# A change to a kernel

A Trainium2 kernel in Tile. Each change is traced through the code before it is run; then its result is given, and at the end why.

## The inputs

From the reference program:

~~~python
D_MODEL = 1024
BATCH = 1
SEQ = 1024
DEPTH = 2
GRID_W = 64
CTX_LEN = 256
N_EVEN = (DEPTH + 1) // 2
N_ODD = DEPTH // 2
EPS = 1e-6
ROPE_BASE = 10000.0
F32 = jnp.float32
S5_WIDTH = D_MODEL // 2
S5_GROUP = 16
S5_GROUPS = S5_WIDTH // S5_GROUP
S5_STATE = 64
MLA_HEADS = 8
MLA_NOPE = 64
MLA_ROPE = 32
MLA_V = 64
MLA_Q_RANK = D_MODEL // 4
MLA_KV_RANK = D_MODEL // 8
ATT_BLOCK = 128
EVEN_SIZES = (S5_WIDTH, MLA_Q_RANK, MLA_KV_RANK, MLA_ROPE)
EVEN_IN = sum(EVEN_SIZES)
EVEN_MIX = S5_WIDTH + MLA_HEADS * MLA_V
RET_HEADS = 4
RET_DK = 128
RET_DV = 128
RET_CHUNK = 128
RET_QK = RET_HEADS * RET_DK
RET_VW = RET_HEADS * RET_DV
RET_DECAY_OFFSETS = (0.0, 0.5)
HG_HEADS = 4
HG_DK = 128
HG_DV = 128
HG_CHUNK = 64
HG_QK = HG_HEADS * HG_DK
HG_VW = HG_HEADS * HG_DV
ODD_SIZES = (RET_QK, RET_QK, RET_VW, RET_VW, HG_QK, HG_QK, HG_QK, HG_VW, HG_VW)
ODD_IN = sum(ODD_SIZES)
ODD_MIX = RET_VW + HG_VW
D_FF = -(-8 * D_MODEL // (3 * 256)) * 256
~~~

The reference program's inputs, by name, type and shape:

~~~text
x: float32 [1, 1024, 1024]
c: float32 [1, 1024]
ctx: float32 [1, 256, 1024]
c_ctx: float32 [1024]
w_mod: float32 [2, 1024, 6144]
b_mod: float32 [2, 6144]
norm1_g: float32 [2, 1024]
norm2_g: float32 [2, 1024]
ffn_w1: float32 [2, 1024, 2816]
ffn_w3: float32 [2, 1024, 2816]
ffn_w2: float32 [2, 2816, 1024]
w_in_even: float32 [1, 1024, 928]
w_out_even: float32 [1, 1024, 1024]
s5_a_re: float32 [1, 2, 32, 64]
s5_a_im: float32 [1, 2, 32, 64]
s5_log_dt: float32 [1, 2, 32]
s5_b_re: float32 [1, 2, 32, 64, 16]
s5_b_im: float32 [1, 2, 32, 64, 16]
s5_c_re: float32 [1, 2, 32, 16, 64]
s5_c_im: float32 [1, 2, 32, 16, 64]
s5_d: float32 [1, 512]
s5_w_glu: float32 [1, 512, 512]
mla_q_norm: float32 [1, 256]
mla_w_uq: float32 [1, 256, 768]
mla_kv_norm: float32 [1, 128]
mla_w_ukv: float32 [1, 128, 1024]
w_in_odd: float32 [1, 1024, 4608]
w_out_odd: float32 [1, 1024, 1024]
ret_gn: float32 [1, 512]
hg_lb_logits: float32 [2, 512]
hg_gn: float32 [1, 512]
final_norm: float32 [1024]
~~~

## The kernel

This version passes the check below. Parts that the changes do not touch are left out, as marked.

~~~python
import itertools
import math
import types
import concourse.bass as bass
import concourse.tile as tile
from concourse import mybir
F32 = mybir.dt.float32
F32R = mybir.dt.float32r
I32 = mybir.dt.int32
AF = mybir.ActivationFunctionType
ALU = mybir.AluOpType
AX = mybir.AxisListType
PSUM = bass.MemoryType.PSUM
DRAM = bass.MemoryType.DRAM
P = 128
D = 1024
KT = D // P
CTX = 256
LAT = 1024
T = CTX + LAT
KS = 1
GROUP = 2000
DFF = 2816
NF = DFF // P
EPS = 1e-6
SEGS = ((0, 256, 1), (256, 512, 0), (768, 512, 0))
# ... lines 27 to 29 left out
NCH = T // 8
def build(tc, a):
    nc = tc.nc
    V, S, G, PE, Q = nc.vector, nc.scalar, nc.gpsimd, nc.tensor, nc.sync
    SC = 96.0 ** -0.5
    def tt(e, out, in0, in1, op):
        return e.tensor_tensor(out=out, in0=in0, in1=in1, op=op)
    def stt(out, in0, scalar, in1, op0, op1):
        return V.scalar_tensor_tensor(out=out, in0=in0, scalar=scalar, in1=in1, op0=op0, op1=op1)
    con = tc.alloc_tile_pool(name="con", bufs=1)
    big = tc.alloc_tile_pool(name="big", bufs=1)
    xpool = [None]
    def xa_tile(shape, dt, name):
        if xpool[0] is not None:
            xpool[0].release()
        xpool[0] = tc.alloc_tile_pool(name="xa_" + name, bufs=1, side="right", reuse_waits="tile")
        return xpool[0].tile(shape, dt, name=name)
    dram = tc.alloc_tile_pool(name="dram", bufs=1, space=DRAM)
    ident = con.tile([P, P], F32, name="ident")
    Q.dma_start(out=ident, in_=a["ident"])
    cols = con.tile([P, 64], F32, name="cols")
    Q.dma_start(out=cols, in_=a["cols"])
# ... lines 52 to 60 left out
    Q.dma_start(out=bmod, in_=a["bmod"])
    mod = con.tile([P, 2, 6, 2, KT], F32, name="mod")
# ... lines 63 to 68 left out
    Q.dma_start(out=cin, in_=a["cin"])
    cst = con.tile([P, KT, 32], F32, name="cst")
    V.memset(cst, 0.0)
    S.activation(out=cst[:, :, 0:2], in_=cin, func=AF.Silu)
# ... lines 73 to 76 left out
    S.activation(out=lb[:, 1:3], in_=lb[:, 1:3], func=AF.Exp)
    tt(V, lb[:, 2], lb[:, 1], lb[:, 2], ALU.add)
    V.reciprocal(out=lb[:, 2], in_=lb[:, 2])
    tt(V, lb[:, 0], lb[:, 1], lb[:, 2], ALU.mult)
    V.tensor_scalar(out=lb[:, 1], in0=lb[:, 0], scalar1=-1.0, scalar2=1.0, op0=ALU.mult, op1=ALU.add)
    def mod_done(l, part, ps, pp):
        sb = con.tile([P, 256], F32, name="modsb", tag="msb")
        S.copy(out=sb, in_=ps)
# ... lines 85 to 95 left out
        ps = []
        for k in range(KT):
            def step(split=False, k=k):
                if not ps:
                    ps.append(pp.tile([P, 256], F32, name="psmod", tag="mod", bufs=1))
                w = next(wp)
                Q.dma_start(out=w, in_=a["w_mod"][l, k * P:(k + 1) * P, part * D:part * D + D])
                def mm():
                    for j in range(4):
                        PE.matmul(ps[0][32 * j:32 * j + 32, :], cst[:, k, :], w[:, j * 256:(j + 1) * 256],
                                  start=(k == 0), stop=(k == KT - 1), tile_position=(0, 32 * j))
                    if k == KT - 1:
                        mod_done(l, part, ps[0], pp)
                if split:
                    return mm
                mm()
            yield step
    def mod_groups(l, raw, pp):
        for part in range(6):
# ... lines 115 to 132 left out
    def rsqrt(out, src, n, scale=1.0):
        v = con.tile([P, 8], F32, name="rsv", tag="rsv", bufs=2)[:, :n]
        V.tensor_scalar(out=v, in0=src, scalar1=scale, scalar2=EPS, op0=ALU.mult, op1=ALU.add)
        tt(G, out, v, nhalf[:, :n], ALU.pow)
    def rstd_col(acc, n, width, pp, tag="aux", bufs=1):
# ... lines 138 to 141 left out
        rs = con.tile([P, 4], F32, name="rs", tag="rs", bufs=3)[:, :n // P]
        rsqrt(rs, pc[:, 0:2 * (n // P):2], n // P)
        return rs
    def rstd_bc(rs, n, pp, tag="aux", bufs=1):
        pr = pp.tile([P, 512], F32, name="prow", tag=tag, bufs=bufs)
# ... lines 147 to 151 left out
    def split(e_hi, hi, lo, src):
        if e_hi is S:
            S.copy(out=hi, in_=src)
        else:
            e_hi.tensor_copy(out=hi, in_=src)
        tt(V, lo, src, hi.bitcast(F32), ALU.subtract)
    def norm_parts(x, pr, l, ps_, pa, hi, lo, wp, seg, tag="sq", bufs=3, width=512):
        t0, n, m = seg
        tms = {}
        def part(i, k):
            sh = mod[:, l, ps_, m, k:k + 1]
            h, g = hi[:, k, t0:t0 + n], lo[:, k, t0:t0 + n]
            if i == 0:
                tms[k] = wp.tile([P, width], F32, name="tm", tag=tag, bufs=bufs)[:, :n]
                stt(tms[k], x[:, k, t0:t0 + n], mod[:, l, pa, m, k:k + 1], pr, ALU.mult, ALU.mult)
                return
            tm = tms[k]
            if i == 1 and k % 2:
                S.activation(out=tm, in_=tm, func=AF.Identity, bias=sh)
                S.copy(out=h, in_=tm)
            elif i == 1:
                S.activation(out=h, in_=tm, func=AF.Identity, bias=sh)
            elif k % 2:
                tt(G, g, tm, h.bitcast(F32), ALU.subtract)
            else:
                stt(g, tm, sh, h.bitcast(F32), ALU.add, ALU.subtract)
        return part
    def norm_apply(x, pr, l, ps_, pa, hi, lo, wp, seg, tag="sq", bufs=2, width=512):
        part = norm_parts(x, pr, l, ps_, pa, hi, lo, wp, seg, tag, bufs, width)
# ... lines 181 to 187 left out
        PE.matmul(ps, wh, xh, start=start, stop=False)
        PE.matmul(ps, wh, xl, start=False, stop=False)
        PE.matmul(ps, wl, xh, start=False, stop=stop)
# ... lines 191 to 193 left out
        return V.tensor_scalar(out=out, in0=in0, scalar1=s1, scalar2=s2, op0=op0, op1=op1)
# ... lines 195 to 220 left out
        are, aim = prm[:, 0], prm[:, 1]
        dt, w1, w2, w3, mag = [new() for _ in range(5)]
# ... lines 223 to 228 left out
        k, r, r2, sn, cs = [new() for _ in range(5)]
# ... lines 230 to 252 left out
        V.reciprocal(out=den, in_=den)
# ... lines 254 to 275 left out
        V.tensor_copy(out=L12[:, 1, 1], in_=pwi[:, 8])
# ... lines 277 to 318 left out
        Q.dma_start(out=m_d[:, d, :, g0:g0 + 4].rearrange("p i g j k -> p i (g j k)"), in_=bm)
# ... lines 320 to 345 left out
        Q.dma_start(out=dk, in_=a["s5_mask"])
# ... lines 347 to 363 left out
    pp = tc.alloc_tile_pool(name="p1", bufs=1, reuse_waits="tile", space=PSUM)
    wp = tc.alloc_tile_pool(name="w1", bufs=1, reuse_waits="tile")
    prm = sa.tile([P, 3, 32], F32, name="prm")
    Q.dma_start(out=prm, in_=a["s5_a"])
# ... lines 368 to 375 left out
        t0, n, m = seg
        Q.dma_start(out=x[:, :, t0:t0 + n], in_=a["xT"][:, :, t0:t0 + n])
    early = wp.tile([P, 5120], F32, name="early", tag="early")
    ring = itertools.cycle([early[:, D * i:D * i + D] for i in range(4)])
    us = itertools.cycle([early[:, 4096 + 512 * i:4608 + 512 * i] for i in range(2)])
    def wev(src, raws=None):
        wh = wp.tile([P, KT, P], F32R, name="wh", tag="wh", bufs=3)
        wl = wp.tile([P, KT, P], F32R, name="wl", tag="wl", bufs=3)
# ... lines 384 to 386 left out
        for i, raw in enumerate(raws):
# ... lines 388 to 394 left out
    def wev_all(src, raws=None):
# ... lines 396 to 399 left out
        def __init__(self, seg):
            self.seg, self.k = seg, 0
            self.acc = xpool[0].tile([P, 512], F32, name="acc", bufs=2)
        def step(self, n):
            t0, w, m = self.seg
            for k in range(self.k, self.k + n):
                src = x[:, k, t0:t0 + w]
                if k == 0:
                    S.activation(out=self.acc[:, :w], in_=src, func=AF.Square)
                else:
                    sq = xpool[0].tile([P, 512], F32, name="sq", bufs=3)
                    S.activation(out=sq[:, :w], in_=src, func=AF.Square)
                    tt(V, self.acc[:, :w], self.acc[:, :w], sq[:, :w], ALU.add)
            self.k += n
        def col(self):
            return rstd_col(self.acc, self.seg[1], 0, pp, "pt")
    def mm_k(ps, w, seg, k):
        t0, n, m = seg
        mm3(ps, w[0][:, k, :], w[1][:, k, :], hh[:, k, t0:t0 + n], hl[:, k, t0:t0 + n], k == 0, k == KT - 1)
    def proj_mm(w, seg):
        ps = pp.tile([P, 512], F32, name="psmm", tag="mm", bufs=3)[:, :seg[1]]
# ... lines 421 to 424 left out
        t0, n, m = seg
        uS = next(us)[:, :n].rearrange("p (s n) -> p s n", s=8)
        S.copy(out=uS.rearrange("p s n -> p n s")[:, :, ::-1], in_=ps.rearrange("p (n s) -> p n s", s=8))
        Q.dma_start(out=u_d[:, i, :, t0 // 8:(t0 + n) // 8].rearrange("s c n -> c s n"), in_=uS)
# ... lines 429 to 431 left out
        for _ in range(n):
# ... lines 433 to 436 left out
        for _ in range(n):
# ... lines 438 to 441 left out
        t0, n, m = seg
# ... lines 443 to 447 left out
        rs = None
# ... lines 449 to 468 left out
        return rs, [(i, ps[i], seg) for i in range(3)]
    with tc.manual_schedule():
        load_x(SEGS[0])
        st = [Stats(seg) for seg in SEGS[:2]]
        st[0].step(8)
        m1, m0 = [list(mod_steps(0, part, ring, pp)) for part in (1, 0)]
        for step in m1[:3]:
            step()
        rs = st[0].col()
        for step in m1[3:6]:
            step()
        pr = rstd_bc(rs, CTX, pp)
        s5p = s5_powers(sa)
        next(s5p)
        for step in m1[6:]:
            step()
        for step in m0[:7]:
# ... lines 486 to 495 left out
        Q.dma_start(out=bcb[:, :, 0:512], in_=a["s5_bc"][:, 0:2].rearrange("p f g k -> p f (g k)"))
        Q.dma_start(out=bcc[:, :, 0:512], in_=a["s5_bc"][:, 2:4].rearrange("p f g k -> p f (g k)"))
# ... lines 498 to 506 left out
        rs, prev = three(w, SEGS[0], pr, [], st[1].col, after0)
        fl(2)
        st.append(Stats(SEGS[2]))
        pr = rstd_bc(rs, 512, pp)
        fm(2)
        rs, prev = three(w, SEGS[1], pr, prev, st[2].col, lambda k: st[2].step(2 if k == 0 else 1 if k < 7 else 0))
        pr = rstd_bc(rs, 512, pp)
        fm(4)
        _, prev = three(w, SEGS[2], pr, prev, None, lambda k: None)
# ... lines 516 to 529 left out
        for _ in range(n):
# ... lines 531 to 533 left out
    def raw():
        return sb.tile([P, KT, P], F32, name="wraw", tag="raw", bufs=3)
# ... lines 536 to 543 left out
        Q.dma_start(out=ug[16 * s:16 * s + 16], in_=u_d[s].rearrange("t (g k) n -> k (t g) n", k=16))
    Q.dma_start(out=ug_d, in_=ug)
    s5q(2)
    def lat_norm(seg):
        t0, n, m = seg
# ... lines 549 to 561 left out
    ws = [wev_all(a["w_even"][4 + i], [raw()]) for i in range(3)]
    for si, seg in enumerate(SEGS):
# ... lines 564 to 569 left out
    Q.dma_start(out=rope, in_=a["rope_m"])
    wkr = wp.tile([P, KT, 2, 64], F32R, name="wkr", tag="wh", bufs=3)
    rw = raw()[:, :, 0:64]
    Q.dma_start(out=rw, in_=a["w_kr"])
    split(S, wkr[:, :, 0], wkr[:, :, 1], rw)
    for (t0, n, m) in SEGS:
        ps = pp.tile([P, 512], F32, name="psmm", tag="mm", bufs=3)
# ... lines 577 to 583 left out
        S.copy(out=kt2[0:64, :n], in_=ps[64:128, :n])
# ... lines 585 to 590 left out
        S.copy(out=kt2[0:32, :n].bitcast(F32R), in_=kt1[0:32, :n])
        tt(V, kt1[0:32, :n], kt1[0:32, :n], kt2[0:32, :n], ALU.subtract)
        Q.dma_start(out=kr_d[0, :, tsl], in_=kt2[0:32, :n])
        Q.dma_start(out=kr_d[1, :, tsl], in_=kt1[0:32, :n])
# ... lines 595 to 599 left out
    for (src, th, tl) in ((a["w_uk"], ukh, ukl), (a["w_uv"], uvh, uvl)):
        rw = t512("wraw")
        Q.dma_start(out=rw, in_=src.rearrange("p h c -> p (h c)"))
# ... lines 603 to 608 left out
        Q.dma_start(out=ml[:, :gn], in_=min_d[:, d, g0:g0 + gn])
# ... lines 610 to 621 left out
    for j, (t0, n, m) in enumerate(SEGS):
# ... lines 623 to 628 left out
    Q.dma_start(out=wq, in_=a["w_uqr"])
# ... lines 630 to 632 left out
        for (t0, n, m) in SEGS:
# ... lines 634 to 662 left out
    def attention(wp, pp):
# ... lines 664 to 672 left out
        wx = [wp.tile([P, D], F32R, name=f"wx{i}") for i in range(4)]
# ... lines 674 to 722 left out
            B.st = wp.tile([P, 4, 4], F32, name="st", bufs=3)
# ... lines 724 to 774 left out
            of = wp.tile([P, 512], F32, name="of", bufs=2)
# ... lines 776 to 841 left out
            pr = pp.tile([P, 512], F32, name="pr", tag="S", bufs=4)[:, :P]
# ... lines 843 to 850 left out
        def y_gelu(i):
            yg.append(wp.tile([P, T], F32, name="yg", tag="pt", bufs=8))
            S.activation(out=yg[i].rearrange("p (n t) -> p t n", t=8), in_=ys[i], func=AF.Gelu_apprx_tanh)
        def y_split(i):
            tag, n = (("kb", 4), ("pt", 8))[i // 2]
            yh.append(wp.tile([P, T], F32R, name="yh", tag=tag, bufs=n))
            yl.append(wp.tile([P, T], F32R, name="yl", tag=tag, bufs=n))
            V.tensor_copy(out=yh[i], in_=yg[i])
            tt(G if i % 2 else V, yl[i], yg[i], yh[i].bitcast(F32), ALU.subtract)
        last = [[(m_unit, 15, "S", 4), (y_load, 2), (y_load, 3), (o_load, 0, 1, 2)], [(r_unit, 3, 4), (y_gelu, 0)],
# ... lines 861 to 866 left out
        slots = [(None, [(q_unit, 0, 1)])]
# ... lines 868 to 888 left out
        slots = slots[::-1]
        n = 0
        while slots or cq or px or pc or pd:
# ... lines 892 to 896 left out
            pair = cq.pop(0) if cq and (n > 5) else None
# ... lines 898 to 946 left out
        return yg, yh, yl, wx, [wp.tile([P, w], F32, name=n, bufs=2)[:, :512] for n, w in (("of", 512), ("mo", 576))]
# ... lines 948 to 955 left out
    flat = []
    with tc.manual_schedule():
        yg, yh, yl, wx, sgs = attention(wp, pp)
# ... lines 959 to 965 left out
    xpool[0] = tc.alloc_tile_pool(name="nrm", bufs=1, side="right", reuse_waits="tile")
# ... lines 967 to 974 left out
    for i in range(4):
# ... lines 976 to 980 left out
        raw = wp.tile([P, 4, P], F32, name="wgr", tag="t2k", bufs=6)
        Q.dma_start(out=raw, in_=a["w_glu"][i])
        wh = wp.tile([P, 4, P], F32R, name="wgh", tag="t2k", bufs=6)
        wl = wp.tile([P, 4, P], F32R, name="wgl", tag="t2k", bufs=6)
# ... lines 985 to 995 left out
    pre = []
    for t0, n, m in HSEGS[0]:
        pre.append(pp.tile([P, 512], F32, name="pso", tag="S", bufs=4))
# ... lines 999 to 1003 left out
    def wunit(src, rp=None):
        raw = rp.tile([P, KT, P], F32, name="fraw", bufs=4) if rp else ww.tile([P, KT, P], F32, name="wraw", tag="wr", bufs=2)
        Q.dma_start(out=raw, in_=src)
        wh = ww.tile([P, KT, P], F32R, name="wh", tag="wh", bufs=2)
        wl = ww.tile([P, KT, P], F32R, name="wl", tag="wl", bufs=2)
# ... lines 1009 to 1013 left out
    class Acc:
        def __init__(self, pool, segs, pre=""):
            self.acc = [pool.tile([P, n], F32, name=f"acc{pre}{i}") for i, (t0, n, m) in enumerate(segs)]
            self.segs, self.rs = segs, [None] * len(segs)
        def add(self, i, xd, d, pool, e=G):
            t0, n, m = self.segs[i]
            src, acc = xd[:, t0:t0 + n], self.acc[i]
            if d == 0:
                S.activation(out=acc, in_=src, func=AF.Square)
            else:
                sq = pool.tile([P, XW], F32, name="sq", tag="pu", bufs=PUB)[:, :n]
                S.activation(out=sq, in_=src, func=AF.Square)
                tt(e, acc, acc, sq, ALU.add)
        def col(self, i, pp):
            self.rs[i] = rstd_col(self.acc[i], self.segs[i][1], 0, pp)
        def bc(self, i, pp):
            return rstd_bc(self.rs[i], self.segs[i][1], pp)
    MIXK = (4, 5, 6, 7, 0, 1, 2, 3)
    def out_proj(l, x, load, w, hi, lo, segs, acc, pool, pp, order, pre=(), late=None, rp=None, save=None):
        ws = [None] * len(pre)
        for d in range(KT):
            done = d < len(pre)
            while len(ws) < min(d + 2, KT):
                ws.append(wunit(w[len(ws)], rp if len(ws) > len(pre) + 1 else None))
            if not done:
                wh, wl = ws[d]
# ... lines 1040 to 1054 left out
    def prep(l, ps_, pa, x, acc, segs, save, pp):
        for i, (t0, n, m) in enumerate(segs):
# ... lines 1057 to 1059 left out
            pr = acc.bc(i, pp)
# ... lines 1061 to 1066 left out
    def combos(x, nh, ops, xs):
        b11, b12 = x[:, 0:4, 0:nh], x[:, 0:4, nh:2 * nh]
        b21, b22 = x[:, 4:8, 0:nh], x[:, 4:8, nh:2 * nh]
# ... lines 1070 to 1090 left out
    class Ffn:
        def __init__(self, l, nh, segs, ops, ring, pool, rpool, pp, fill=lambda raw: iter(())):
            self.l, self.nh, self.segs, self.ops, self.ring, self.pool, self.pp = l, nh, segs, ops, ring, pool, pp
            self.pend, self.rpool, self.tpool = None, rpool, pool
            self.fill = fill(self.raw)
            self.pre = [self.raws("ffn_w1", 0), self.raws("ffn_w3", 0)]
# ... lines 1097 to 1101 left out
        def raw(self, src):
            r = self.rpool.tile([P, KT, P], F32, name="fraw", bufs=4)
            Q.dma_start(out=r if len(src.shape) == 3 else r.rearrange("p k c -> p (k c)"), in_=src)
            return r
        def raws(self, n, j):
            return [self.raw(a[n][self.l, 2 * j + i]) for i in range(2)]
        def wset(self, n, j):
            r1, r2 = self.pre.pop(0) if self.pre else self.raws(n, j)
            a11, a12, a21, a22 = r1[:, 0:4], r1[:, 4:8], r2[:, 0:4], r2[:, 4:8]
            s = [self.pool.tile([P, 4, P], F32, name="fsum", bufs=2) for _ in range(2)]
            w = [self.wsplit(a11)]
            tt(G, s[0], a21, a22, ALU.add)
            w.append(self.wsplit(s[0]))
            tt(G, s[1], s[0], a11, ALU.subtract)
            w.append(self.wsplit(s[1]))
            tt(G, s[0], a12, s[1], ALU.subtract)
            w.append(self.wsplit(s[0]))
            tt(G, a21, a11, a21, ALU.subtract)
            w.append(self.wsplit(a21))
            w.append(self.wsplit(a12))
            w.append(self.wsplit(a22))
            return w
        def ps(self):
            return self.pp.tile([P, 512], F32, name="psf", tag="p", bufs=6)
        def tmp(self):
            return self.tpool.tile([P, XW], F32, name="pu", tag="pu", bufs=PUB)[:, :self.nh]
        def seven(self, w, o, done, order=range(7)):
            nh = self.nh
            A, B, C = [self.ps()[:, :nh] for _ in range(3)]
            def prod(ps, i, start):
                (wh, wl), (xh, xl) = w[i], self.ops[i]
                for k in range(4):
                    mm = [(wh, xh), (wh, xl), (wl, xh)]
                    for j, (u, v) in enumerate(mm):
                        PE.matmul(ps, u[:, k], v[:, k], start=start and k == 0 and j == 0, stop=(k == 3 and j == 2),
                                  skip_group_check=True)
            p1, p5, u2, u3 = [self.tmp() for _ in range(4)]
            def step(i):
                if i == 0:
                    prod(A, 0, True)
                    S.copy(out=p1, in_=A)
                elif i == 1:
                    prod(C, 1, True)
                    S.copy(out=p5, in_=C)
                elif i == 2:
                    prod(B, 2, True)
                    tt(V, u2, p1, B, ALU.add)
                elif i == 3:
                    prod(C, 3, False)
                    tt(V, o[0], u2, C, ALU.add)
                    done(1, o[0])
                elif i == 4:
                    prod(B, 4, False)
                    tt(V, u3, p1, B, ALU.add)
                    tt(G, o[2], u3, p5, ALU.add)
                    done(3, o[2])
                elif i == 5:
                    prod(A, 5, False)
                    done(0, A)
                else:
                    prod(B, 6, False)
                    tt(V, o[1], p1, B, ALU.add)
                    done(2, o[1])
            for i in order:
                step(i)
        def pair(self, j):
            nh = self.nh
            s = self.pool.tile([P, 4, nh], F32, name="s")
            c = self.pool.tile([P, 3, nh], F32, name="c")
            g = [self.pool.tile([P, 4, nh], F32R, name=n) for n in ("gh", "gl")]
            self.seven(self.wset("ffn_w1", j), [s[:, i] for i in (1, 2, 3)],
                       lambda i, v: S.activation(out=s[:, i], in_=v, func=AF.Silu))
            self.w2()
            if 0 < j < NF // 2 - 1:
                next(self.fill, None)
            def gate(i, v):
                tt(G if i and j < NF // 2 - 1 else V, s[:, i], s[:, i], v, ALU.mult)
                split(S, g[0][:, i], g[1][:, i], s[:, i])
            self.seven(self.wset("ffn_w3", j), [c[:, i] for i in range(3)], gate)
            g = [v.rearrange("p (f t) n -> p f (t n)", f=2) for v in g]
            self.pend = j, g
        def w2_load(self):
            j, g = self.pend
            r = [self.raw(a["ffn_w2"][self.l, (2 * j + i) * P:(2 * j + i + 1) * P]) for i in range(2)]
            return [[self.wsplit(r[i][:, 4 * h:4 * h + 4]) for i in range(2)] for h in range(2)]
        def w2_units(self, w, units):
            g, x = self.pend[1], self.x
            ps = [self.ps() for _ in units]
            for f in range(2):
                for u, (i, d) in enumerate(units):
                    t0, n, m = self.p_segs[i]
                    wh, wl = w[d // 4][f]
                    mm3(ps[u][:, :n], wh[:, d % 4], wl[:, d % 4], g[0][:, f, t0:t0 + n], g[1][:, f, t0:t0 + n],
                        f == 0, f == 1)
            for u, (i, d) in enumerate(units):
                t0, n, m = self.p_segs[i]
                xd = x[:, d, t0:t0 + n]
                stt(xd, ps[u][:, :n], mod[:, self.l, 5, m, d:d + 1], xd, ALU.mult, ALU.add)
        def w2(self, first=4):
            if self.pend:
                w = self.w2_load()
                us = [(i, d) for d in range(KT) for i in range(len(self.p_segs))]
                self.w2_units(w, us[:first])
                for u in us[first:]:
                    self.w2_units(w, [u])
            self.pend = None
        def run(self, p, x, mid):
            self.x, self.p_segs = x, self.segs[p]
# ... lines 1210 to 1215 stand in the diff
    def stats(acc, segs, x, pool):
        for d in range(0, KT, 2):
            for d in (d, d + 1):
                for i in range(len(segs)):
                    acc.add(i, x[:, d], d, pool)
            yield
    def mix2(*v):
        return [x for y in zip(*v) for x in y]
    XW, PUB = 384, 5
    x_d = dram.tile([P, KT, T], F32, name="x_d")
    xs_d = dram.tile([2, P, KT, HALF[0]], F32, name="xs_d")
    x = two(HALF[0], 2)
    wf = tc.alloc_tile_pool(name="w5", bufs=1, reuse_waits="tile")
    pp = tc.alloc_tile_pool(name="p5", bufs=1, reuse_waits="tile", space=PSUM)
    opx = wf.tile([P, 7680], F32R, name="opx")
    accs = [Acc(xpool[0], HSEGS[0])]
    fr = tc.alloc_tile_pool(name="fr", bufs=1, side="right", reuse_waits="tile")
    for _ in range(4):
        fr.tile([P, KT, P], F32, name="fraw", bufs=4)
    v = slots([(opx, 0, 7680), (flat[0], 0, 5120), (flat[1], 0, 5120)], 1280, 14)
    ops = [[v[2 * i + j].rearrange("p (k t) -> p k t", k=4) for j in range(2)] for i in range(7)]
    rs = mix2(*[slots([(f, 5120, 10240)], 1024, 5) for f in flat])
    ww = tc.alloc_tile_pool(name="ww", bufs=1, reuse_waits="tile")
    for p in range(2):
        if p:
            accs.append(Acc(xpool[0], HSEGS[p]))
# ... lines 1242 to 1247 left out
        out_proj(0, x[p], load, a["w_oe"], mh[p], ml[p], HSEGS[p], accs[p], ww, pp, OK, () if p else [pre])
        if p == 0:
            for _ in itertools.chain(prep(0, 3, 4, x[0], accs[0], HSEGS[0], xs_d[0], pp), combos(x[0], 320, ops, xs_d[0])):
# ... lines 1251 to 1253 left out
    f = Ffn(0, 320, HSEGS, ops, itertools.cycle(rs), wp, fr, pp,
            lambda raw: mod_groups(1, raw, pp))
    cb = combos(x[1], 320, ops, xs_d[1])
    f.run(0, x[0], itertools.chain([0], prep(0, 3, 4, x[1], accs[1], HSEGS[1], xs_d[1], pp), itertools.islice(cb, 1)))
    next(cb)
    f.w2()
    acc = Acc(xpool[0], HSEGS[0])
    f.run(1, x[1], itertools.chain(stats(acc, HSEGS[0], x[0], wp),
                                   prep(1, 0, 1, x[0], acc, HSEGS[0], x_d[:, :, 0:HALF[0]], pp)))
    hh, hl = halves(HALF[0])
    f.ring = iter(rs[6:])
    w2 = f.w2_load()
    for k in range(KT):
        S.copy(out=hh[0][:, k], in_=x[0][:, k])
        tt(G if k % 2 else V, hl[0][:, k], x[0][:, k], hh[0][:, k].bitcast(F32), ALU.subtract)
    acc = Acc(xpool[0], HSEGS[1])
    with tc.manual_schedule(engines={PE.engine}):
        for i, d in itertools.product(range(2), range(KT)):
            if i or d > 3:
                f.w2_units(w2, [(i, d)])
            elif d == 0:
                f.w2_units(w2, [(0, j) for j in range(4)])
            acc.add(i, x[1][:, d], d, wp, V if i else G)
            if i == 1 and d == 4:
                acc.col(0, pp)
        pr = acc.bc(0, pp)
    norm_apply(x[1], pr, 1, 0, 1, hh[1], hl[1], wp, HSEGS[1][0], "pu", PUB, XW)
# ... lines 1281 to 1285 left out
    ww = tc.alloc_tile_pool(name="ww", bufs=1, reuse_waits="tile")
    with tc.tile_pool(name="w6b", bufs=1, reuse_waits="tile") as wp, tc.tile_pool(name="p6b", bufs=2, reuse_waits="tile", space=PSUM) as pp:
# ... lines 1288 to 1298 left out
        def ev_copy(dst):
            return lambda ps, t0, n: S.copy(out=dst[:, t0 - CTX:t0 - CTX + n], in_=ps)
        def ev_silu(dst):
            return lambda ps, t0, n: S.activation(out=dst[:, t0 - CTX:t0 - CTX + n], in_=ps, func=AF.Silu)
        qr = wp.tile([P, LAT], F32, name="qr", bufs=2)
        sg = wp.tile([P, LAT], F32, name="sg", bufs=2)
        first = [(wunit(a["w_odd"][16]), ev_copy(qr)), (wunit(a["w_odd"][32]), ev_silu(sg))]
# ... lines 1306 to 1356 left out
        def tail(c0, on, gn, sg, tile_i, mix=None):
# ... lines 1358 to 1461 left out
        for h in range(4):
            def ev_rope(dst, sc):
                def ev(ps, t0, n):
# ... lines 1465 to 1469 left out
                    r2 = wp.tile([P, 512], F32, name="r2")
# ... lines 1471 to 1483 left out
            for d in range(2):
                tt(G if d else V, qs[:, d], qT.rearrange("p (c t) -> p c t", c=8),
# ... lines 1486 to 1496 left out
            if h == 3:
                flat = [big.tile([P, KT * T], F32R, name="mix", tag=t) for t in ("H1", "H0")]
# ... lines 1499 to 1501 left out
                pre = [pp.tile([P, 512], F32, name="pso", tag="mm", bufs=2) for _ in range(2)]
                def oproj(d, ks):
                    for k in ks:
                        mm3(pre[d], wo[d][0][:, k], wo[d][1][:, k], mh[0][:, k], ml[0][:, k],
                            k == MIXK[0], k == MIXK[-1])
                todo = list(MIXK[:-1])
                def hook():
                    ready = iter(todo[:])
                    for no, ns in ((0, 0), (0, 2), (1, 2), (1, 1), (1, 1), (1, 1)):
                        for _ in range(no):
                            k = todo.pop(0)
                            for d in range(2):
                                oproj(d, [k])
                        for k in itertools.islice(ready, ns):
                            mix_split(0, k)
                        yield
            def ret_po(c0):
# ... lines 1519 to 1532 left out
                for c in range(4):
                    V.tensor_scalar(out=on[:, c], in0=po[:, c], scalar1=mv[:, c, 0:1], scalar2=rr[:, c:c + 1],
                                    op0=ALU.subtract, op1=ALU.mult)
                return on
            if h < 3:
                for c0 in (0, 4):
                    tail(c0, ret_po(c0), retg[:, h:h + 1], sg, h)
                continue
            with tc.manual_schedule(engines={PE.engine}):
# ... lines 1542 to 1544 left out
                tail(0, on[0], retg[:, h:h + 1], sg, h, mix)
# ... lines 1546 to 1548 left out
                tail(4, on[1], retg[:, h:h + 1], sg, h, mix)
    XW, PUB = 512, 5
    LH = ((0, 512, 0),)
    xpool[0].release()
    hold = tc.alloc_tile_pool(name="hold", bufs=1, side="right", reuse_waits="tile")
    opx = hold.tile([P, 8192], F32R, name="opx")
    for _ in range(4):
        hold.tile([P, KT, P], F32, name="fraw", bufs=4)
    xpool[0] = tc.alloc_tile_pool(name="x8", bufs=1, side="right", reuse_waits="tile")
    x = [xpool[0].tile([P, KT, 512], F32, name=f"x{i}") for i in range(2)]
    wp = tc.alloc_tile_pool(name="w8", bufs=1, reuse_waits="tile")
    pp = tc.alloc_tile_pool(name="p8", bufs=1, reuse_waits="tile", space=PSUM)
    for tag in ("room", "aux"):
        pp.tile([P, 512], F32, name="room", tag=tag)
    part = lambda t, i: t[:, 2048 * i:2048 * i + 2048]
    pairs = [(part(opx, 0), part(opx, 1)), (part(flat[0], 0), part(flat[1], 0)), (part(flat[0], 1), part(flat[1], 1)),
             (part(flat[0], 4), part(flat[1], 4)), (part(flat[0], 2), part(flat[1], 2)), (part(opx, 2), part(opx, 3)),
             (part(flat[0], 3), part(flat[1], 3))]
    ops = [[v.rearrange("p (k t) -> p k t", k=4) for v in hl_] for hl_ in pairs]
    def mix_b():
        mix_load(1)
        for k in MIXK[:-1]:
            mix_split(1, k)
    kk = [slice(0, 2), slice(2, 4)]
    def cut(i, src):
        for k in kk:
            split(S, ops[i][0][:, k], ops[i][1][:, k], src[:, k])
# ... lines 1576 to 1607 stand in the diff
    cut(3, b22)
    sub(b12, b21, b12)
    cut(4, b11)
# ... lines 1611 to 1631 stand in the diff
    for t in range(2):
# ... lines 1633 to 1683 stand in the diff
            if k > 4:
                tt(G, xk, xk, prs, ALU.mult)
                S.activation(out=xk, in_=xk, func=AF.Copy, scale=fng[:, k:k + 1])
            else:
# ... lines 1688 to 1729 stand in the diff
    hold.release()
    finish(con, big, dram)
def finish(*pools):
    for p in reversed(pools):
        p.release()
def _rope(dim):
    import numpy as np
    rows = LAT // 64
    r, col = np.meshgrid(np.arange(rows, dtype=np.float32), np.arange(64, dtype=np.float32), indexing="ij")
    quarter = dim // 4
    inv = np.float32(10000.0) ** (-np.arange(quarter, dtype=np.float32) / np.float32(quarter))
    ang = np.concatenate([r.reshape(-1, 1) * inv, col.reshape(-1, 1) * inv], axis=-1).astype(np.float32)
    return np.cos(ang).T.astype(np.float32), np.sin(ang).T.astype(np.float32)
def _constants():
    import numpy as np
    f = np.float32
    c = {"ident": np.eye(P, dtype=f)}
    co, si = _rope(32)
    tab = np.zeros((P, 2, LAT), f)
    cc = np.repeat(co, 2, axis=0)
    ss = np.repeat(si, 2, axis=0)
    ss[0::2] *= -1
    tab[:, 0] = np.tile(cc, (4, 1))
    tab[:, 1] = np.tile(ss, (4, 1))
    c["rope_m"] = tab
    co, si = _rope(128)
    c["rope_r"] = np.ascontiguousarray(np.stack([np.concatenate([co, co]), np.concatenate([si, -si])], 1))
# ... lines 1757 to 1779 left out
def _lay(inp):
# ... lines 1781 to 1784 left out
    def units(w, M=P):
        K, N = w.shape
# ... lines 1787 to 1803 left out
    wr = np.stack([wq[..., 64:], wq[..., 64 + sw]], 3).reshape(2, P, 2, 4, 2, 32)
    o["w_uqr"] = wr.transpose(1, 2, 4, 0, 3, 5).reshape(P, 4, 2, P)
# ... lines 1806 to 1811 left out
    for n in ("ffn_w1", "ffn_w3"):
        o[n] = np.stack([units(w) for w in g[n]])
    o["ffn_w2"] = g["ffn_w2"]
# ... lines 1815 to 1842 left out
~~~

## The check

Each version is built for the chip and then run in the instruction-level simulator with its race detector on. The run must end, and the outputs must be finite and agree with the reference within bounds. A version can fail by a data race, a semaphore race, a deadlock, NaN or inf, wrong values, a read of memory that it has not written, or a refusal by the build. The simulator fills memory that was never written with NaN and refuses most reads of bytes that still belong to an earlier tile. Tile gives a tile its slot at its first write; tiles of one tag take their slots in the order in which the code first writes them, while other ready work may be reordered; a deadlock over slots is found when the kernel is built. The race detector takes semaphore waits and drains, with what follows from them, as order. Queue order serves between TensorE's matmuls and transposes, except in the row-tile case below; on another engine it does not order a compute instruction's write after an earlier compute instruction's read, whatever the distance. It also counts as data races, when nothing orders them, two engines on one PSUM bank and 32-partition quadrant, reads included; two matmuls from different row tiles of one tiling mode into one bank and quadrant; and two Pool instructions in which different Q7 cores both read or both write the same 16 partitions, the cores being counted from each operand's start partition. A wait on an engine's compute instruction covers its earlier compute instructions. Most reads of SBUF or PSUM bytes last written under another tensor's name are refused, padding included.

## Change 1, to the kernel above

~~~diff
--- before.py
+++ after.py
@@ -1210,6 +1210,167 @@
             for j in range(NF // 2):
                 self.pair(j)
                 next(mid, None)
+    class WSet:
+        def __init__(self, f, n, j):
+            self.f, self.s = f, []
+            self.r = f.pre.pop(0) if f.pre else [f.raw(a[n][f.l, 2 * j + i]) for i in range(2)]
+            self.w = {}
+        def get(self, i):
+            if i not in self.w:
+                r1, r2 = self.r
+                a11, a12, a21, a22 = r1[:, 0:4], r1[:, 4:8], r2[:, 0:4], r2[:, 4:8]
+                if i == 1:
+                    src = self.f.fsum()
+                    tt(G, src, a21, a22, ALU.add)
+                    self.s.append(src)
+                elif i == 2:
+                    src = self.f.fsum()
+                    tt(G, src, self.s[0], a11, ALU.subtract)
+                    self.s.append(src)
+                elif i == 3:
+                    src = self.s[0]
+                    tt(G, src, a12, self.s[1], ALU.subtract)
+                elif i == 4:
+                    src = a21
+                    tt(G, src, a11, a21, ALU.subtract)
+                else:
+                    src = {0: a11, 5: a12, 6: a22}[i]
+                o = next(self.f.ring)
+                o = [o[:, 512 * i:512 * i + 512].rearrange("p (k c) -> p k c", c=P) for i in range(2)]
+                split(S, o[0], o[1], src)
+                self.w[i] = o
+            return self.w[i]
+    class Gate:
+        def __init__(self, l, nh, ops, ring, raw):
+            self.l, self.nh, self.ops, self.ring, self.rawt = l, nh, ops, ring, raw
+            self.pre = []
+            self.pre = [[self.raw(a[n][l, i]) for i in range(2)] for n in ("ffn_w1", "ffn_w3")]
+        def pools(self, spool, tpool, pp):
+            self.spool, self.tpool, self.pp = spool, tpool, pp
+        def raw(self, src):
+            r = self.rawt()
+            Q.dma_start(out=r if len(src.shape) == 3 else r.rearrange("p k c -> p (k c)"), in_=src)
+            return r
+        def fsum(self):
+            return self.spool.tile([P, 4, P], F32, name="fsum", bufs=2)
+        def wset(self, n, j):
+            return WSet(self, n, j)
+        def seven(self, w, o, done):
+            nh, st = self.nh, {}
+            def ps(n):
+                if n not in st:
+                    st[n] = self.pp.tile([P, 512], F32, name="psf", tag="p", bufs=6)[:, :nh]
+                return st[n]
+            def tmp(n):
+                st[n] = self.spool.tile([P, nh], F32, name="pu", bufs=3)
+                return st[n]
+            def prod(n, i, start):
+                (wh, wl), (xh, xl) = w.get(i), self.ops[i]
+                for k in range(4):
+                    for j, (u, v) in enumerate([(wh, xh), (wh, xl), (wl, xh)]):
+                        PE.matmul(ps(n), u[:, k], v[:, k], start=start and k == 0 and j == 0, stop=(k == 3 and j == 2),
+                                  skip_group_check=True)
+                return st[n]
+            def step(i):
+                if i == 0:
+                    v = prod("A", 0, True)
+                    S.copy(out=tmp("p1"), in_=v)
+                elif i == 1:
+                    v = prod("C", 1, True)
+                    S.copy(out=tmp("p5"), in_=v)
+                elif i == 2:
+                    tt(V, o[0], st["p1"], prod("B", 2, True), ALU.add)
+                elif i == 3:
+                    tt(V, o[0], o[0], prod("C", 3, False), ALU.add)
+                    done(1, o[0])
+                elif i == 4:
+                    tt(V, o[2], st["p1"], prod("B", 4, False), ALU.add)
+                    tt(G, o[2], o[2], st["p5"], ALU.add)
+                    done(3, o[2])
+                elif i == 5:
+                    done(0, prod("A", 5, False))
+                else:
+                    tt(V, o[1], st["p1"], prod("B", 6, False), ALU.add)
+                    done(2, o[1])
+            return step
+        def pair(self, j, store, head=None, mid=None):
+            nh, have = self.nh, set()
+            s = self.spool.tile([P, 4, nh], F32, name="s", bufs=1)
+            b11, b12, b21, b22 = [s[:, n] for n in range(4)]
+            c = []
+            def gate(i, v):
+                tt(V, s[:, i], s[:, i], v, ALU.mult)
+                have.add(i)
+                if i == 3:
+                    store(3, b22)
+                if i in (1, 3) and {1, 3} <= have:
+                    tt(G, c[3], b22, b12, ALU.subtract)
+                    store(4, c[3])
+                if i == 0:
+                    store(0, b11)
+                if i < 2 or i == 3:
+                    if {0, 1, 3} <= have:
+                        tt(G, b12, b12, b11, ALU.subtract)
+                        store(1, b12)
+                        tt(G, c[4], c[3], b11, ALU.add)
+                        store(2, c[4])
+                else:
+                    store(5, b21)
+                    tt(G, c[3], b21, c[4], ALU.subtract)
+                    store(6, c[3])
+            def silu(i, v):
+                S.activation(out=s[:, i], in_=v, func=AF.Silu)
+            args = ([s[:, i] for i in (1, 2, 3)], silu), (c, gate)
+            st = [self.seven(w, *v) for w, v in zip(head, args)] if head else []
+            for t in st:
+                t(0)
+                t(5)
+            if head:
+                yield
+            ct = self.tpool.tile([P, 5, nh], F32, name="c")
+            c.extend(ct[:, i] for i in range(5))
+            for n, v in zip(("ffn_w1", "ffn_w3"), args):
+                w = None if head else self.wset(n, j)
+                t = st.pop(0) if head else self.seven(w, *v)
+                for i in range(0 if head else 7):
+                    w.get(i)
+                for i in (1, 2, 3, 4, 6) if head else range(7):
+                    t(i)
+                if mid and n == "ffn_w1":
+                    mid()
+            yield
+    W2_ORDER = (0, 5, 1, 3, 2, 4, 6)
+    def w2_op(l, i, j, raw, fsum, slot, t_d):
+        wh, wl = slot[:, 0:512], slot[:, 512:1024]
+        w = a["ffn_w2"][l, 2 * j * P:(2 * j + 2) * P].rearrange("(f p) c -> p f c", p=P)
+        if i == 2:
+            Q.dma_start(out=wl.bitcast(F32), in_=t_d[1, j])
+            split(S, wh, wl, wl.bitcast(F32))
+            return wh, wl
+        r = raw().rearrange("p (f k) c -> p f (k c)", f=2)
+        if i in (0, 5, 6):
+            q, c = {0: (0, 0), 5: (1, 0), 6: (1, 512)}[i]
+            Q.dma_start(out=r[:, 0], in_=w[:, q, c:c + 512])
+            src = r[:, 0]
+        elif i == 1:
+            src = fsum()
+            Q.dma_start(out=r, in_=w[:, :, 512:])
+            tt(G, src, r[:, 0], r[:, 1], ALU.add)
+            Q.dma_start(out=t_d[0, j], in_=src)
+        elif i == 4:
+            src = fsum()
+            Q.dma_start(out=r.rearrange("p f c -> p (f c)"), in_=w[:, 0])
+            tt(G, src, r[:, 0], r[:, 1], ALU.subtract)
+        else:
+            src, s = raw().rearrange("p (f k) c -> p f (k c)", f=2)[:, 0], fsum()
+            Q.dma_start(out=r[:, 1], in_=t_d[0, j])
+            Q.dma_start(out=r[:, 0], in_=w[:, 0, 0:512])
+            Q.dma_start(out=src, in_=w[:, 1, 0:512])
+            tt(G, s, r[:, 1], r[:, 0], ALU.subtract)
+            Q.dma_start(out=t_d[1, j], in_=s)
+            tt(G, src, src, s, ALU.subtract)
+        split(S, wh, wl, src)
+        return wh, wl
     def slots(parts, n, c):
         v = [t[:, i:i + n] for t, t0, t1 in parts for i in range(t0, t1 - n + 1, n)]
         return v[:c]
@@ -1576,32 +1737,48 @@
     def sub(out, in0, in1):
         for e, k in zip((V, G), kk):
             tt(e, out[:, k], in0[:, k], in1[:, k], ALU.subtract)
-    def normed(p, acc):
-        acc.col(0, pp)
-        pr = acc.bc(0, pp)
-        for k in range(KT):
+    def normed(p, pr, ks):
+        for k in ks:
             h = x[p][:, k]
             stt(h, h, mod[:, 1, 4, 0, k:k + 1], pr, ALU.mult, ALU.mult)
             S.activation(out=h, in_=h, func=AF.Identity, bias=mod[:, 1, 3, 0, k:k + 1])
     b11, b12, b21, b22 = x[0][:, 0:4], x[1][:, 0:4], x[0][:, 4:8], x[1][:, 4:8]
+    g_d = dram.tile([7, NF // 2, P, 512], F32, name="g_d")
+    fraw = lambda: hold.tile([P, KT, P], F32, name="fraw", bufs=4)
+    slots8 = []
+    first = [part(flat[i], 4)[:, c:c + 1024] for i in range(2) for c in (0, 1024)]
     for p in range(2):
         acc = Acc(hold, LH)
         out_proj(1, x[p], lambda d: Q.dma_start(out=x[p][:, d], in_=x_d[:, d, 512 * p:512 * p + 512]),
                  a["w_oo"], mh[p], ml[p], LH, acc, wp, pp, MIXK, () if p else [[v] for v in pre], None if p else mix_b, hold,
                  lambda d: Q.dma_start(out=xs_d[p, :, d, 0:512], in_=x[p][:, d]))
         if p == 0:
-            normed(0, acc)
+            acc.col(0, pp)
+            normed(0, acc.bc(0, pp), range(KT))
             cut(0, b11)
             cut(5, b21)
+    f = Gate(1, 512, ops, itertools.chain(first, (v for v in iter(lambda: next(slots8[0]), None))), fraw)
+    w1, w3 = [f.wset(n, 0) for n in ("ffn_w1", "ffn_w3")]
+    for w in (w1, w3):
+        for i in (0, 5):
+            w.get(i)
     wp.release()
     ww.release()
     wr = tc.alloc_tile_pool(name="wr8", bufs=1, reuse_waits="tile")
-    ring = wr.tile([P, 8192], F32R, name="ring")
-    for _ in range(2):
-        wr.tile([P, 4, P], F32, name="fsum", bufs=2)
-    normed(1, acc)
+    ring = [wr.tile([P, 1024], F32R, name=f"ring{i}") for i in range(4)]
+    for n, w, b in (("fsum", 512, 2), ("s", 2048, 1), ("pu", 512, 3)):
+        for _ in range(b):
+            wr.tile([P, w], F32, name=n, bufs=b)
+    f.pools(wr, None, pp)
+    store = lambda j: lambda i, v: Q.dma_start(out=g_d[i, j], in_=v)
+    pair0 = f.pair(0, store(0), (w1, w3))
+    next(pair0)
+    acc.col(0, pp)
+    pr = acc.bc(0, pp)
+    normed(1, pr, range(4))
     sub(b12, b12, b11)
     cut(1, b12)
+    normed(1, pr, range(4, KT))
     sub(b12, b22, b12)
     cut(2, b12)
     sub(b11, b12, b11)
@@ -1611,21 +1788,14 @@
     cut(6, b12)
     xpool[0].release()
     f8 = tc.alloc_tile_pool(name="f8", bufs=1, side="right", reuse_waits="tile")
-    ring2 = f8.tile([P, 2048], F32R, name="ring2")
-    g_d = dram.tile([NF // 2, P, 4, 512], F32, name="g_d")
-    f = Ffn(1, 512, None, ops, itertools.cycle(slots([(ring, 0, 8192), (ring2, 0, 2048)], 1024, 10)), wr, hold, pp)
+    ring2 = [f8.tile([P, 1024], F32R, name=f"ring2{i}") for i in range(5)]
+    slots8.append(itertools.cycle(ring + ring2))
     f.tpool = f8
-    for j in range(NF // 2):
-        s = f8.tile([P, 4, 512], F32, name="s")
-        c = f8.tile([P, 3, 512], F32, name="c")
-        f.seven(f.wset("ffn_w1", j), [s[:, i] for i in (1, 2, 3)],
-                lambda i, v: S.activation(out=s[:, i], in_=v, func=AF.Silu), (0, 5, 1, 2, 3, 4, 6) if j == 0 else range(7))
-        def gate(i, v):
-            tt(V, s[:, i], s[:, i], v, ALU.mult)
-            if i in (0, 2):
-                Q.dma_start(out=g_d[j, :, i:i + 2], in_=s[:, i:i + 2])
-        f.seven(f.wset("ffn_w3", j), [c[:, i] for i in range(3)], gate)
+    next(pair0)
+    for j in range(1, NF // 2):
+        next(f.pair(j, store(j)))
     f8.release()
+    slots8[0] = itertools.cycle(ring + [v[:, c:c + 1024] for v in pairs[6] for c in (0, 1024)])
     pp.release()
     xb = tc.alloc_tile_pool(name="xb", bufs=1, side="right", reuse_waits="tile")
     xo = xb.tile([P, KT, LAT], F32, name="xo")
@@ -1633,51 +1803,37 @@
         Q.dma_start(out=xo[:, :, 512 * t:512 * t + 512], in_=xs_d[t, :, :, 0:512])
     pp = tc.alloc_tile_pool(name="p9", bufs=1, reuse_waits="tile", space=PSUM)
     bank = lambda: pp.tile([P, 512], F32, name="pso", tag="o", bufs=8)
-    wslots = itertools.cycle([part(ring, i) for i in (2, 3, 0)])
-    gslots = itertools.cycle([v for hl_ in pairs for v in hl_] + [part(ring, 1)])
-    NG = 15
-    held = {}
-    def g_load(fi):
-        r = f.raw(g_d[fi // 2, :, 2 * (fi % 2):2 * (fi % 2) + 2])
-        v = next(gslots)
-        h, l = v[:, 0:1024], v[:, 1024:2048]
-        split(S, h, l, r.rearrange("p k c -> p (k c)"))
-        held[fi] = h, l
-    def w_load(f0, grp):
-        r = hold.tile([P, KT, P], F32, name="fraw", bufs=4).rearrange("p k c -> p (k c)").rearrange("p (f c) -> p f c", f=2)
-        Q.dma_start(out=r, in_=a["ffn_w2"][1, f0 * P:(f0 + 2) * P, 512 * grp:512 * grp + 512].rearrange("(f p) c -> p f c", p=P))
-        v = next(wslots)
-        wh, wl = [v[:, 1024 * i:1024 * i + 1024].rearrange("p (f c) -> p f c", f=2) for i in range(2)]
-        split(S, wh, wl, r)
-        return wh, wl
-    def mms(ps, w, fi, d, t0, n, first, last):
-        wh, wl = [v[:, fi % 2, P * d:P * d + P] for v in w]
-        h, l = [v[:, t0:t0 + n] for v in held[fi]]
-        c = t0 % 512
-        o = ps[:, c:c + n]
+    xslots = itertools.cycle([v[:, c:c + 1024] for hl_ in pairs[:6] for v in hl_ for c in (0, 1024)])
+    fsum = lambda: wr.tile([P, 4, P], F32, name="fsum", bufs=2).rearrange("p k c -> p (k c)")
+    def x_op(i, j):
+        v = next(xslots)
+        h, l = v[:, 0:512], v[:, 512:1024]
+        Q.dma_start(out=l.bitcast(F32), in_=g_d[i, j])
+        split(S, h, l, l.bitcast(F32))
+        return h, l
+    def mms(o, w, xx, b, t0, n, first, last):
+        (wh, wl), (h, l) = [v[:, P * b:P * b + P] for v in w], [v[:, t0:t0 + n] for v in xx]
         PE.matmul(o, wh, h, start=first, stop=False, skip_group_check=True)
         PE.matmul(o, wh, l, start=False, stop=False, skip_group_check=True)
         PE.matmul(o, wl, h, start=False, stop=last, skip_group_check=True)
     accs = [hold.tile([P, 512], F32, name=n) for n in ("acc0", "sum1")]
-    SEG = ((0, 512), (512, 256), (768, 256))
-    def out_add(ps, d, si, e):
-        t0, n = SEG[si]
+    def put(o, d, t0, n):
         xk = xo[:, d, t0:t0 + n]
-        stt(xk, ps[:, t0 % 512:t0 % 512 + n], mod[:, 1, 5, 0, d:d + 1], xk, ALU.mult, ALU.add)
+        stt(xk, o, mod[:, 1, 5, 0, d:d + 1], xk, ALU.mult, ALU.add)
+    def stat(d, t0, n, e=G):
+        xk = xo[:, d, t0:t0 + n]
         acc = accs[t0 // 512][:, t0 % 512:t0 % 512 + n]
         if d == 0:
             S.activation(out=acc, in_=xk, func=AF.Square)
         else:
-            sq = wr.tile([P, 4, P], F32, name="fsum", bufs=2).rearrange("p k c -> p (k c)")[:, :n]
+            sq = fsum()[:, :n]
             S.activation(out=sq, in_=xk, func=AF.Square)
             tt(e, acc, acc, sq, ALU.add)
-    def col(si):
-        t0, n = SEG[si]
+    def col(t0, n):
         return rstd_col(accs[t0 // 512][:, t0 % 512:t0 % 512 + n], n, 0, pp, "o", 8)
-    def scale(si, rs):
-        t0, n = SEG[si]
+    def scale(t0, n, rs):
         pr = rstd_bc(rs, n, pp, "o", 8)
-        prs = wr.tile([P, 4, P], F32, name="fsum", bufs=2).rearrange("p k c -> p (k c)")[:, :n]
+        prs = fsum()[:, :n]
         S.copy(out=prs, in_=pr)
         for k in (5, 0, 6, 1, 7, 2, 3, 4):
             xk = xo[:, k, t0:t0 + n]
@@ -1688,42 +1844,40 @@
                 stt(xk, xk, fng[:, k:k + 1], pr, ALU.mult, ALU.mult)
         for k in range(0, KT, 2):
             Q.dma_start(out=a["out"][:, k:k + 2, t0:t0 + n], in_=xo[:, k:k + 2, t0:t0 + n])
-    order1 = list(range(NF))
-    order2 = list(range(NF - NG + 1, NF)) + list(range(NF - NG + 1))
+    NJ, NT = NF // 2, 3
+    t_d = dram.tile([2, NJ, P, 512], F32, name="t_d")
+    DEST = {0: (1, 2, 3), 5: (0,), 1: (3,), 3: (1,), 2: (1,), 4: (3,), 6: (2,)}
+    DONE = {5: (0, 0), 2: (0, 512), 4: (4, 512)}
     with tc.manual_schedule(engines={PE.engine}):
-        ps = [bank() for _ in range(8)]
-        for n_, fi in enumerate(order1):
-            if fi % 2 == 0:
-                w = w_load(fi, 0)
-            g_load(fi)
-            for b in range(8):
-                mms(ps[b], w, fi, b % 4, 512 * (b // 4), 512, n_ == 0, n_ == NF - 1)
-        for b in range(8):
-            for si in ((0,) if b < 4 else (1, 2)):
-                out_add(ps[b], b % 4, si, G)
-        ps = [bank() for _ in range(8)]
-        tail = order2[-4:]
-        ws = {}
-        for n_, fi in enumerate(order2):
-            if fi % 2 == 0:
-                ws[fi] = ws[fi + 1] = w_load(fi, 1)
-            if fi <= NF - NG:
-                g_load(fi)
-            if fi in tail:
-                continue
-            for b in range(8):
-                mms(ps[b], ws[fi], fi, b % 4, 512 * (b // 4), 512, n_ == 0, False)
-        rs = None
-        for si, (t0, n) in enumerate(SEG):
-            for d in range(4):
-                for fi in tail:
-                    mms(ps[d + 4 * (t0 // 512)], ws[fi], fi, d, t0, n, False, fi == tail[-1])
-                out_add(ps[d + 4 * (t0 // 512)], 4 + d, si, V if si == 2 else G)
-                if si and d == 1:
-                    rs = col(si - 1)
-                if si and d == 3:
-                    scale(si - 1, rs)
-        scale(2, col(2))
+        for i in W2_ORDER:
+            if i in (0, 1, 2):
+                ps = [bank() for _ in range(4)]
+            new, end = i in (0, 1, 2), i in (5, 3, 6)
+            wx = [None] * NJ
+            for j in range(NJ):
+                wx[j] = w2_op(1, i, j, fraw, fsum, next(slots8[0]), t_d), x_op(i, j)
+                if j < NJ - NT:
+                    for b in range(4):
+                        mms(ps[b], *wx[j], b, 0, 512, new and j == 0, False)
+                if i == 6 and j == 1:
+                    rs = col(512, 512)
+                if i == 6 and j == 3:
+                    scale(512, 512, rs)
+            for t0, n in ((0, 256), (256, 256)) if i == 6 else ((0, 512),):
+                for b in range(4):
+                    for j in range(NJ - NT, NJ):
+                        mms(ps[b][:, t0:t0 + n], *wx[j], b, t0, n, False, end and j == NJ - 1)
+                    for u in DEST[i]:
+                        put(ps[b][:, t0:t0 + n], 4 * (u // 2) + b, 512 * (u % 2) + t0, n)
+                    if i in DONE:
+                        stat(DONE[i][0] + b, DONE[i][1], 512)
+                    if i == 6:
+                        stat(4 + b, t0, n, V if t0 else G)
+                        if t0 and b == 1:
+                            rs = col(0, 256)
+                        if t0 and b == 3:
+                            scale(0, 256, rs)
+        scale(256, 256, col(256, 256))
     pp.release()
     xb.release()
     wr.release()
~~~

### Trace

1. The hunks, in order.
- Hunk 1 adds `WSet`, `Gate` and `w2_op`. Tags: `fraw` (4), `fsum` (2), `pu` (3), `s` (1), `c`, PSUM `p` (6). DRAM: `t_d`.
- Hunk 2 splits `normed`, makes `g_d` [7, 11, 128, 512], uses `part(flat[i], 4)` as four early weight slots, reshapes `wr`, and runs the head of pair 0.
- Hunk 3 makes `ring2` five tiles, drives `f.pair`, and resets `slots8[0]`.
- Hunk 4 adds `xslots`, `x_op`, `put`, `stat`.
- Hunk 5 replaces the w2 loop with seven products over 11 pairs on tag `o` (8 banks).

2. `WSet.get`. The operands are w0=a11, w1=a21+a22, w2=w1−a11, w3=a12−w2, w4=a11−a21, w5=a12, w6=a22. Is `a21` overwritten too early? Index 4 writes it, and index 1, its other reader, comes first in both `range(7)` and (0,5,1,2,3,4,6). `get(0)` and `get(5)` run before `f.pools`, but neither calls `fsum`.

3. `Gate.seven`, with Mi = wi·opsi. o[0] = M0+M2, then plus bank C = M1+M3. o[2] = M0+(M2+M4)+M1. A = M0+M5. o[1] = M0+M2+M4+M6. These equal the sums of `Ffn.seven`. A, C and B are separate `psf` tiles, each opened by one `start=True`. `tt(V, o[0], o[0], prod(...))` has one PSUM input, and the G add touches SBUF only.

4. The early slots. `first` covers columns 8192:10240 of both `flat` tiles, the same bytes as `pairs[3]`, hence `ops[3]`. Does `cut(3, b22)` destroy weights still needed? The four slots hold w0 and w5 of each set, read only in `t(0)` and `t(5)`, inside the first `next(pair0)`, which precedes `cut(3, b22)`. Both accesses are on the same tile, so Tile orders the write after those reads. The layout of `mh`/`ml` in `flat` is left out; the slot writes come after both `out_proj` calls. The fifth `next(self.f.ring)` is `get(1)` in the second `next(pair0)`, after `slots8.append`.

5. Slot counts in the gate phase.
- `fraw`: `Gate.__init__` takes all 4. The w1 pair frees after w1's `get(6)`, the w3 pair after w3's. Pair 1 asks only after that.
- `pu`: p1 of w1, p1 of w3 and p5 of w1 make 3. p5 of w3 is written after w1's steps 4 and 6 have freed two.
- Ring: 4+5 = 9 slots, and a set takes 7 before its matmuls, so no slot is rewritten ahead of its readers in code order.
- `c` is allocated after the first `yield`, when `f.tpool = f8`.
No count exceeds its pool.

6. `gate` stores, normal order 1, 3, 0, 2. At 3: g3=b22, c3=b22−b12 → g4. At 0: g0=b11, b12−b11 → g1, c4=c3+b11 → g2. At 2: g5=b21, b21−c4 → g6. Head order 0, 1, 3, 2: at 3 `{0, 1, 3} <= have` first holds, and c3 is formed a few lines above the overwrite of `b12`. All seven are stored for each j from 0 to 10. The rewrite of `c[3]` after `store(4, c[3])` is a tracked write-after-read on the tile `c`.

7. `normed` split. `sub(b12, b12, b11)` needs x[1][0:4], done by `range(4)`. `sub(b12, b22, b12)` needs x[1][4:8], done on the line before it. `pr` stays live in `aux` over both calls.

8. Space. `wr`: old 32+4 = 36 KiB, new 16+4+8+6 = 34 KiB. `f8`: old 8+8+6+10 = 32 KiB, new 20+10 = 30 KiB. Both shrink. The PSUM tags of `p8` are those used before.

9. `w2_op`. With a11=w[:,0,0:512], a12=w[:,1,0:512], a21=w[:,0,512:], a22=w[:,1,512:]: i=1 gives a21+a22 → `t_d[0, j]`; i=3 gives s=that−a11 → `t_d[1, j]` and a12−s; i=4 loads the row of 1024 and gives a11−a21; i=2 reads `t_d[1, j]`. In `W2_ORDER`, 1 precedes 3 and 3 precedes 2, so every `t_d` read has its writer. The view `r` is [128, 2, 512]; for i in (0,5,6) only `r[:, 0]` is written and read.

10. In-place split. `Q.dma_start(out=l.bitcast(F32), in_=g_d[i, j])` is fp32 on both sides, so it is no casting DMA, which the Trainium skill, "DMA: Bandwidth & Descriptors", reserves for the GpSimd queue. `S.copy` writes `h`, then the V subtract reads `l` and `h` and writes `l` over exactly its input. The matmul's last writer is an engine write typed F32R. On a builder rule for an earlier fp32 write to such a tile the Trainium skill does not say; the printed operands are legal.

11. `DEST`. u=0 is rows 0–3, tokens 0; u=1 rows 0–3, tokens 512; u=2 rows 4–7, tokens 0; u=3 rows 4–7, tokens 512.
- u0 = M0+M5.
- u1 = M0 + (M1+M3) + M2.
- u3 = M0 + M1 + (M2+M4).
- u2 = M0 + (M2+M4+M6).
These match step 3, and `put` is linear in the bank.

12. Accumulation. `start` is `new and j == 0`, once per fresh bank over all 512 columns. The puts after i=0, 1, 2, 4 read a bank before `stop`. The Trainium skill, "PSUM — Partial Sum Buffer", states that a synchronised read inside a group is allowed, that the last flag has no effect, and that vector accesses leave the bits alone, so i=5, 3, 4, 6 add on. At i=6 the read of columns 0:256 and the matmuls into 256:512 share a bank, but within one tile, where Tile serialises two engines.

13. Slots in the w2 phase. Weight slots: 4 ring + 4 from `pairs[6]` = 8; x slots: 24 from `pairs[:6]`, disjoint from `part(flat, 3)`. Only j = 8, 9, 10 are held unread, 3 against 8. Banks: i=0 takes 4, i=1 the other 4, i=2 reuses the first 4 after the puts of i=5. At i=6 four are free for `col` and `scale`. At i=3 two `fraw` and one `fsum` are live; at i=6 `w2_op` takes no `fsum`, so `prs` leaves one for `sq`.

14. Statistics. `accs[0]` is opened by d=0 at i=5 and gets d=4–7 at i=6; `accs[1]` is opened at i=2 and finished at i=4. Each `stat` follows the last `put` to its block. `col(512, 512)` runs at i=6, j=1. `col(0, 256)` runs at t0=256, b=1, after all four stats of the first half. The three `scale` calls cover 1024 tokens.

15. Weighing. Algebra, slot counts and writers all close. The extra combinations add fp32 rounding of the kind the first two weight matrices already carry. The riskiest new access is the reuse of `part(flat[i], 4)`, closed by `next(pair0)` standing before `cut(3, b22)`. Next come the bank reads before `stop`, under `skip_group_check=True`, and the bitcast DMA. The version is expected to pass.

Verdict before the run: it passes the check (chance of passing: 73 in 100).

### Result

The version passed the check. It also gave the right result on a Trainium2 chip.

## Why change 1 passed

A near version deadlocked:

~~~text
DeadlockException: Deadlock detected!
Tile fraw_24170 (needed by I-24171, InstDMACopy from kernel.py::1006) is waiting for a slot of tag 'fraw' (without tag= or offset=, a tile's tag is its name) of pool 'hold' (bufs=4); all of that tag's slots are held by fraw_24087, fraw_24089, fraw_24091, fraw_24093.
If the tiles on a line above must be live at the same time, raise bufs= for their tag or give some of them another tag.
  line 1982, in kernel: with tile.TileContext(nc, schedule_with_timeline_sim=True) as tc:
~~~

From that version to this one (the hunks that bear on the fault; 5 others are left out):

~~~diff
--- before.py
+++ after.py
@@ -1745,5 +1748,4 @@
     slots8 = []
     first = [part(flat[i], 4)[:, c:c + 1024] for i in range(2) for c in (0, 1024)]
-    f = Gate(1, 512, ops, itertools.chain(first, (v for v in iter(lambda: next(slots8[0]), None))), fraw)
     for p in range(2):
         acc = Acc(hold, LH)
@@ -1756,4 +1758,5 @@
             cut(0, b11)
             cut(5, b21)
+    f = Gate(1, 512, ops, itertools.chain(first, (v for v in iter(lambda: next(slots8[0]), None))), fraw)
     w1, w3 = [f.wset(n, 0) for n in ("ffn_w1", "ffn_w3")]
     for w in (w1, w3):
~~~

The tightest place is the tag `fraw` of pool `hold`, with `bufs=4`. `Gate.__init__` loads two matrices with two raw tiles each, 4 tiles in all, which is every slot. `out_proj` draws on the same tag: it is passed `hold` as `rp`, and `wunit` calls `rp.tile([P, KT, P], F32, name="fraw", bufs=4)` followed by a DMA into it.

The rule comes from the checker's description: tiles of one tag are first written in code order, and a slot is taken at the first write.

In the near version `f = Gate(1, 512, ops, ...)` stood before `for p in range(2):`. Its four tiles were written first, and their readers, the `w.get(i)` calls up to `get(6)`, come after both `out_proj` calls; all but `get(0)` and `get(5)` also come after `wp.release()` and `ww.release()`. The DMA in `wunit` then needs a fifth slot. The message fits: `fraw_24170`, needed by the `InstDMACopy` of line 1006, which is `Q.dma_start(out=raw, in_=src)` in `wunit`, waits while four tiles hold all slots; in code order the first four tiles of that tag to be written are the ones from `Gate.__init__`. The build found the cycle, so no program existed.

This version places the `f = Gate(...)` line after the loop. Every `wunit` tile is then written first, and the four prefetch tiles wait only for earlier work. Both `fraw` users are needed for the fault; the original kernel likewise created `Ffn` after the loop.

The trace in hindsight. Step 5 decided it by counting slots, but for `fraw` it looked only forward, to pair 1. It noted that `Gate.__init__` takes all 4 slots and never tested this against the `wunit` loads of `out_proj` on the same tag, the place where the near version deadlocked. Step 15 named the reuse of `part(flat[i], 4)` as riskiest instead. Step 4 rested on left-out lines for the layout of `mh`/`ml`, and step 8 on sums with part of the pools unseen. The result settles the doubts on the bitcast DMA into an F32R slot, the bank reads before `stop`, the space totals and the added rounding; the chip run also gave the right result.

To carry over. When a change adds a prefetch that fills every slot of a pool tag, list the other users of that tag between the prefetch and its last reader in code order. One more first write in that span, before any of the prefetched tiles has had its last reader, needs a slot that only later code frees.
